# A change to a kernel

A Trainium2 kernel in raw Bass. Each change is traced through the code before it is run; then its result is given, and at the end why.

## The inputs

From the reference program:

~~~python
D_MODEL = 1024
BATCH = 1
SEQ = 128
DEPTH = 2
DEC_BATCH = 1
DEC_SEQ = 512
PAST_LEN = 256
GRID_W = 64
D_MIX = D_MODEL
N_DIFF_HEADS = 4
DIFF_HEAD_DIM = 64
DIFF_V_DIM = 2 * DIFF_HEAD_DIM
D_DIFF_QK = N_DIFF_HEADS * 2 * DIFF_HEAD_DIM
D_DIFF = N_DIFF_HEADS * DIFF_V_DIM
N_MLA_HEADS = 4
MLA_NOPE_DIM = 64
MLA_ROPE_DIM = 32
MLA_V_DIM = 128
Q_LORA = 256
KV_LORA = 128
D_MLA = N_MLA_HEADS * MLA_V_DIM
D_IN_PROJ = 2 * D_DIFF_QK + D_DIFF + Q_LORA + KV_LORA + MLA_ROPE_DIM
D_FF = 2816
N_EXPERTS = 8
TOP_K = 2
D_FF_EXPERT = 1408
N_DENSE = (DEPTH + 1) // 2
N_MOE = DEPTH // 2
ROPE_THETA = 10000.0
RMS_EPS = 1e-6
Q_BLOCK = 128
kernel_name = "hymba_diffmla_diffusion_step"
~~~

The reference program's inputs, by name, type and shape:

~~~text
x_prompt: float32 [1, 128, 1024]
x_sample: float32 [1, 512, 1024]
cache_diff_k: float32 [1, 2, 256, 4, 128]
cache_diff_v: float32 [1, 2, 256, 4, 128]
cache_mla_ckv: float32 [1, 2, 256, 128]
cache_mla_krope: float32 [1, 2, 256, 32]
c: float32 [1, 1024]
c_ctx: float32 [1024]
w_ada: float32 [2, 1024, 6144]
b_ada: float32 [2, 6144]
norm_mix_g: float32 [2, 1024]
norm_ffn_g: float32 [2, 1024]
w_in: float32 [2, 1024, 1952]
mla_q_norm_g: float32 [2, 256]
mla_kv_norm_g: float32 [2, 128]
w_uq: float32 [2, 256, 384]
w_uk: float32 [2, 128, 256]
w_uv: float32 [2, 128, 512]
diff_lq1: float32 [2, 64]
diff_lk1: float32 [2, 64]
diff_lq2: float32 [2, 64]
diff_lk2: float32 [2, 64]
diff_subln_g: float32 [2, 128]
w_o: float32 [2, 1024, 1024]
w_gate: float32 [1, 1024, 2816]
w_up: float32 [1, 1024, 2816]
w_down: float32 [1, 2816, 1024]
router: float32 [1, 1024, 8]
moe_w_gate: float32 [1, 8, 1024, 1408]
moe_w_up: float32 [1, 8, 1024, 1408]
moe_w_down: float32 [1, 8, 1408, 1024]
final_norm_g: float32 [1024]
~~~

## The kernel

This version passes the check below. Parts that the changes do not touch are left out, as marked.

~~~python
import math
from contextlib import ExitStack
import numpy as np
import concourse.bass as bass
from concourse import mybir
P = 128
D_MODEL, KC = 1024, 8
N_LAT, N_PROMPT = 512, 128
T = N_LAT + N_PROMPT
TX = T + 2
TT = T // P
PAST = 256
NKEY = PAST + T
KT = NKEY // P
LAT_KEYS = PAST + N_LAT
DEPTH = 2
HEADS, HD = 4, 64
QL, KVL, ROPE, NOPE = 256, 128, 32, 64
MQK = NOPE + ROPE
D_FF, FC = 2816, 22
NE, D_FFE, FCE = 8, 1408, 11
SLOTS = 17
GRID_W, THETA, EPS = 64, 10000.0, 1e-6
D_SCALE, M_SCALE = HD ** -0.5, MQK ** -0.5
ITEMS = HEADS * TT
N_ITEMS = HEADS * (TT - 1) + 1
def items_before(l, f):
    return (2 * l + f) * N_ITEMS
V_BADA, V_MIX, V_FFN, V_FIN, V_QN, V_KVN, V_SUB = 0, 96, 112, 128, 136, 140, 142
NV = 144
RING, RING_F = 3, 2048
SUBS_KEPT, SUB_F = 2, 1024
TH = T // 2
GAINS_EARLY = 5
FF_HALF = (range(0, 12), range(12, FC))
MRING, PIECE_F = 9, 2048
# ... lines 37 to 48 left out
EPIECES = expert_pieces()
NPC = len(EPIECES)
# ... lines 51 to 83 left out
def rows_at(j):
    return rows_until_down(KC, 0) if j == len(FF_HALF[0]) else rows_until(j)
# ... lines 86 to 114 left out
def plan():
    main, aux = {}, {}
    main_freed, aux_freed = [], []
    def m(label, sem, val):
        main[label] = len(main_freed)
        main_freed.append((sem, val))
    def left_out():
        main[("left out", len(main_freed))] = len(main_freed)
        main_freed.append(main_freed[-3])
    def x(label, sem, val):
        aux[label] = len(aux_freed)
        aux_freed.append((sem, val))
# ... lines 127 to 130 left out
    for l in range(DEPTH):
# ... lines 132 to 168 left out
        if l == 0:
            x(("norm", l, "ffn"), "var_ready", 4 * l + 4)
            for half, js in enumerate(FF_HALF):
# ... lines 172 to 174 left out
                for d in range(KC):
                    m(("down", half, d), "x_upd", 8 + 8 * half + d + 1)
        else:
            x(("logits",), "logits_out", 1)
            m(("token_sq",), "var_ready", 4 * l + 4)
# ... lines 180 to 193 stand in the diff
MAIN, AUX, MAIN_FREED, AUX_FREED = plan()
NO_PRODUCT = {n for label, n in MAIN.items() if label[0] in ("left out", "prompt_scores", "ada0", "kr")}
NOT_COUNTED = {n for label, n in AUX.items() if label[0] in ("ada0", "logits") or label[-1] in ("ckv", "cq")}
def products(label):
    n = MAIN[label]
    return 1 + next(k for k in range(n) if n - 1 - k not in NO_PRODUCT)
# ... lines 200 to 202 left out
def sub_pieces():
    subs, labels = [], []
    n_first = 0
    def add(label, piece, ks, cs, group, sem="main_done"):
        labels.append(label)
        value = {"main_done": MAIN, "aux_done": AUX}[sem][group] + 1 if sem != "down_first" else group
# ... lines 209 to 217 left out
        for half in range(2):
# ... lines 219 to 238 left out
def sub_slots():
    slots, last, latest, shared = [], [], {}, 0
# ... lines 241 to 266 left out
def build(nc, d):
    f32, i32, u32 = mybir.dt.float32, mybir.dt.int32, mybir.dt.uint32
# ... lines 269 to 275 stand in the diff
    w_ada = d["w_ada"].rearrange("l (k p) n -> l p k n", p=P)
    w_in = d["w_in"].rearrange("l (k p) n -> l p k n", p=P)
# ... lines 278 to 285 left out
    with ctx:
        def sb(name, shape, dt=f32):
            return ctx.enter_context(nc.sbuf_tensor(name, shape, dt))
        sems = {}
        def sem(name):
            sems[name] = ctx.enter_context(nc.semaphore(name))
            return sems[name]
        x_t = sb("x_t", [P, KC, T])
# ... lines 294 to 305 left out
        ident, ones, before = sb("ident", [P, P]), sb("ones", [P, P]), sb("before", [P, P])
# ... lines 307 to 316 left out
        silu = sb("silu", [P, 2, KC])
        prompt_tok = sb("prompt_tok", [P, HEADS, P])
        ada_rows_t = sq[:, :, 0:512]
        router_w = sb("router_w", [P, KC, NE])
        lg = sb("lg", [P, TT, NE])
        rt = sb("rt", [P, 8, TT, NE])
# ... lines 323 to 333 stand in the diff
        AR = ATT + 2 * 512 + RING * RING_F + SMALL_W + KC * TX + 2 * SUBS_KEPT * SUB_F
        HT = KC * TX
        zone_at = (nc.sbuf_base + 31) // 32 * 32
        zone = sb("zone", [P, HT + AR])
        h_t = zone[:, 0:HT].rearrange("p (k n) -> p k n", k=KC)[:, :, 0:T]
        arena = zone[:, HT:HT + AR]
        at = [0]
# ... lines 341 to 366 left out
        in_cos = nc.alloc_sbuf_tensor_at("in_cos", [P, RING_F], f32, offset=early_place)
# ... lines 368 to 392 left out
        HJ = len(FF_HALF[0])
# ... lines 394 to 398 left out
        spare = arena[:, h_split_at + (HJ - KC) * T:h_split_at + KC * TX]
# ... lines 400 to 405 left out
        at[0] = 0
        def zcut(n, pat=None, **kw):
            a = zone[:, at[0]:at[0] + n]
            at[0] += n
            return a.rearrange(pat, **kw) if pat else a
        def zsplit(name, shape, dt=f32r):
            n = int(np.prod(shape[1:]))
            a = nc.alloc_sbuf_tensor_at(name, shape, dt, offset=zone_at + 4 * at[0])
            at[0] += n
            return a
        mraw_f32 = zone[:, 0:MRING * PIECE_F]
        mraw = zsplit("mraw", [P, MRING, PIECE_F], f32)
        xg_at, small_at, tok_at = MRING * PIECE_F, HT + ATT + 1024 + RING * RING_F, HT + h_split_at
# ... lines 419 to 421 left out
        htok = zone[:, tok_at:tok_at + TT * D_MODEL].rearrange("p (t n) -> p t n", t=TT)
        assert xg_at + HT <= HT + ATT + 1024 and small_at + 2 * D_MODEL <= tok_at
        assert tok_at + TT * D_MODEL <= HT + sub_at
        onehot = rb[:].rearrange("p (t n) -> p t n", t=TT)
# ... lines 426 to 451 stand in the diff
        def pair(n):
# ... lines 453 to 461 left out
        const_in, small_in, vec_in, cond_gates = sem("const_in"), sem("small_in"), sem("vec_in"), sem("cond_gates")
# ... lines 463 to 466 left out
        layer_w_in, cache_k_in, cache_v_in, cache_c_in = ([sem(f"{n}{l}") for l in range(DEPTH)] for n in
                                                          ("layer_w_in", "cache_k_in", "cache_v_in", "cache_c_in"))
        kr_copied, kr_summed, kr_done, uq_out = (sem(n) for n in ("kr_copied", "kr_summed", "kr_done", "uq_out"))
        main_done, aux_done = sem("main_done"), sem("aux_done")
# ... lines 471 to 475 left out
        sq_ready, sq_used, acc_ready = sem("sq_ready"), sem("sq_used"), sem("acc_ready")
        var_ready, std_ready, xn_ready, h_ready = sem("var_ready"), sem("std_ready"), sem("xn_ready"), sem("h_ready")
        head_sq, hvar_ready, hstd_ready, tok_normed = (sem(n) for n in ("head_sq", "hvar_ready", "hstd_ready", "tok_normed"))
        lora_ready, raw_ready, rot_used, rope_done = (sem(n) for n in ("lora_ready", "raw_ready", "rot_used", "rope_done"))
# ... lines 480 to 485 left out
        x_upd = sem("x_upd")
# ... lines 487 to 493 left out
        htok_scaled, htok_ready = sem("htok_scaled"), sem("htok_ready")
        no_tokens, tokens_out, tokens_in, rows_out = (sem(n) for n in ("no_tokens", "tokens_out", "tokens_in", "rows_out"))
# ... lines 496 to 501 left out
        m_arrived = [sem(f"m_arrived{i}") for i in range(MRING)]
        w_hi_ready, w_split, pc_done = sem("w_hi_ready"), sem("w_split"), sem("pc_done")
        xs_in, esilu_ready, eact_ready = sem("xs_in"), sem("esilu_ready"), sem("eact_ready")
# ... lines 505 to 517 stand in the diff
        def turn_bank(c):
# ... lines 519 to 521 left out
        def pieces_done(s, n):
            return SPLITS + NPC * s + n + 1
# ... lines 524 to 578 left out
        def _(sp):
# ... lines 580 to 626 left out
            def expert_piece(e, n):
# ... lines 628 to 633 left out
                sp.dma_start(dst, src).then_inc(m_arrived[n % MRING], 16)
            sp.wait_ge(mod_rows, 2 * len(MODS))
            for c in range(2):
                sp.dma_start(gate_rows[c].rearrange("(k p) -> p k", p=P), mod[:, 1, 40:48, c], allow_slow_non_contiguous=True).then_inc(cond_gates, 16)
# ... lines 638 to 640 left out
            sp.wait_ge(pv_evac, items_before(DEPTH, 0))
# ... lines 642 to 651 stand in the diff
            for n in range(FREE_EARLY):
                expert_piece(0, n)
            for t in range(TT):
                sp.wait_ge(htok_ready, t + 1)
                sp.dma_start(token_rows[t * P:(t + 1) * P, :], htok[:, t, :]).then_inc(rows_out, 16)
            sp.wait_ge(slots_ready, 1)
            with sp.Fori(0, SLOTS - 1) as s:
                e = expert(s)
                for n in range(MRING, NPC):
                    sp.wait_ge(w_split, NPC * s + n + 1 - MRING)
                    expert_piece(e, n)
                e = expert(s + 1)
                for n in range(MRING):
                    sp.wait_ge(w_split, NPC * s + n + 1 + NPC - MRING)
                    expert_piece(e, n)
            e = expert(SLOTS - 1)
            for n in range(MRING, NPC):
                sp.wait_ge(w_split, NPC * (SLOTS - 1) + n + 1 - MRING)
                expert_piece(e, n)
            sp.wait_ge(w_split, NPC * (SLOTS - 1) + MRING + FIN_SLOT + 1)
# ... lines 672 to 682 stand in the diff
        def _(pool):
            steps_done = [0]
            def link(ins):
                steps_done[0] += 1
                ins.then_inc(pool_step, 1)
                pool.wait_ge(pool_step, steps_done[0])
# ... lines 689 to 701 left out
            def rope_item(l, r):
# ... lines 703 to 709 left out
                nc.gpsimd.tensor_tensor(out[:, 0:N_LAT], out[:, 0:N_LAT], rtmp[:, n % 2, :], ALU.add).then_inc(rope_done, 1)
            for l in range(DEPTH):
# ... lines 712 to 727 left out
                for h in range(HEADS):
# ... lines 729 to 773 stand in the diff
                pool.wait_ge(xs_in, 16 * (s + 1))
# ... lines 775 to 800 stand in the diff
            act.wait_ge(cond_zero, 1)
# ... lines 802 to 806 left out
            def square(l, kind, k, src, view=lambda a: a):
# ... lines 808 to 810 left out
                nc.scalar.activation(view(sq[:, n % 2, :]), src, ACT.Square).then_inc(sq_ready, 1)
# ... lines 812 to 820 left out
            def modulate(n, l, which, split=True, ks=range(KC)):
                for k in ks:
                    act.wait_ge(xn_ready, 8 * n + k + 1)
                    s0 = 0 if which == 0 else 24
                    for c, (a, b) in enumerate(((0, N_LAT), (N_LAT, T))):
                        ins = nc.scalar.activation(h_t[:, k, a:b], h_t[:, k, a:b], ACT.Identity,
                                                   bias=mod[:, l, s0 + k, c:c + 1],
                                                   scale=gain[:, l, which, k, c:c + 1])
# ... lines 829 to 852 left out
            for l in range(DEPTH):
# ... lines 854 to 931 left out
                def attention(f, between, ahead=lambda i: None):
# ... lines 933 to 952 left out
                    def values_out(i):
# ... lines 954 to 967 left out
                        for n, h in enumerate(heads):
                            ins = nc.scalar.activation(m_out(qt)[:, h, :], ps[:, o + P * n:o + P * n + P], ACT.Copy,
                                                       scale=stat[:, HEADS * qt + h, 4:5])
                        ins.then_inc(pv_evac, 1)
                    def squares(i):
                        qt, heads, _ = item(f, i)
                        act.wait_ge(pv_evac, base + i + 1)
                        for h in heads:
                            ins = nc.scalar.activation(sq[:, i % 2, P * h:P * h + P], d_tok[:, qt, h, :], ACT.Square,
                                                       accum_out=stat[:, HEADS * qt + h, 6:7])
# ... lines 978 to 1022 left out
                def turned_hi(f, tt, n):
                    act.wait_ge(o_turned, N_TURN * l + n + 1)
                    nc.scalar.activation(h_hi[:, 4 * f:4 * f + 4, tt * P:(tt + 1) * P],
                                         ps[:, O_AT:O_AT + 512].rearrange("p (h n) -> p h n", h=4), ACT.Copy,
                                         scale=subg[:, l:l + 1] if f == 0 else 1.0).then_inc(o_hi, 1)
# ... lines 1028 to 1068 left out
                if l == 0:
                    for half, js in enumerate(FF_HALF):
# ... lines 1071 to 1088 left out
                        for d_ in range(KC):
# ... lines 1090 to 1092 left out
                            if half:
# ... lines 1094 to 1100 left out
                                if d_ == 0:
                                    nc.scalar.activation(f_hi[:, :, T:TX], mod[:, 1, 0:8, :], ACT.Copy).then_inc(shift_hi, 1)
            act.wait_ge(groups_done, 4 * DEPTH + 4)
            nc.scalar.activation(logits_t[:, 0:TH], ps[:, 3072:3072 + TH], ACT.Copy)
            nc.scalar.activation(logits_t[:, TH:TX], ps[:, 3584:3584 + TX - TH], ACT.Copy).then_inc(logits_out, 1)
# ... lines 1106 to 1109 left out
            for t in range(TT):
                act.wait_ge(main_done, MAIN[("htok", t)] + 1)
                o = 1024 * (MAIN[("htok", t)] % 3)
                nc.scalar.activation(htok[:, t, :], ps[:, o:o + 1024], ACT.Copy, scale=token_rstd[:, t:t + 1]).then_inc(htok_scaled, 1)
# ... lines 1114 to 1133 stand in the diff
                                     ACT.Copy).then_inc(ehi_ready, 1)
            def piece_hi(s, n):
                act.wait_ge(*expert_arrival(s, n))
                act.wait_ge(pc_done, NPC * s + n + 1)
                a = slice(0, piece_size(n % NPC))
                nc.scalar.activation(w_hi[:, n % SPLITS, a], mraw[:, n % MRING, a], ACT.Copy).then_inc(w_hi_ready, 1)
            def expert_hi(s, last):
# ... lines 1141 to 1144 left out
                def silu(c):
                    act.wait_ge(pc_done, pieces_done(s, EPIECE_AT["gate", c, 4]))
# ... lines 1147 to 1150 left out
                def turned(c):
# ... lines 1152 to 1155 left out
                    else:
                        dst, kn = ea_hi[:, BLK[c][0]:BLK[c][1], :], BLK[c][1] - BLK[c][0]
                        act.wait_ge(pc_done, pieces_done(s, -1))
# ... lines 1159 to 1162 left out
                turned(0)
                silu(1)
# ... lines 1165 to 1177 stand in the diff
                turned("xa")
# ... lines 1179 to 1215 stand in the diff
        @block.vector
        def _(dve):
            steps_done = [0]
            def link(ins):
                steps_done[0] += 1
                ins.then_inc(dve_step, 1)
                dve.wait_ge(dve_step, steps_done[0])
# ... lines 1223 to 1234 left out
            def make_gain(l, which, k0=0, k1=KC):
                at = (V_MIX, V_FFN)[which] + 8 * l
# ... lines 1237 to 1332 left out
            def key_rope(l):
                rows = slice(NOPE, MQK)
# ... lines 1335 to 1351 left out
            def query_sum(l):
                dve.wait_ge(rot_used, 9 * l + 9)
                for h in range(HEADS):
                    rows = slice(ROPE * h, ROPE * h + ROPE)
# ... lines 1356 to 1669 left out
            nc.vector.tensor_scalar(token_rstd, ps[:, o:o + T].rearrange("p (t n) -> p t n", n=P)[:, :, 0], 1.0 / D_MODEL, EPS, ALU.mult, ALU.add).then_inc(var_ready, 1)
# ... lines 1671 to 1679 left out
            nc.vector.tensor_tensor(lg[:, TT - 1], lg[:, TT - 1], by_c[:, 1], ALU.add).then_inc(lg_ready, 1)
# ... lines 1681 to 1684 left out
                return a.rearrange("p t e o -> p t (e o)")
# ... lines 1686 to 1691 stand in the diff
            link(nc.vector.tensor_tensor(flat(cmp_b[:]), flat(cmp_b[:]), small[:, 0:64].unsqueeze(1).to_broadcast([P, TT, NE * NE]), ALU.mult))
            link(nc.vector.tensor_tensor(flat(cmp_a[:]), flat(cmp_a[:]), flat(cmp_b[:]), ALU.add))
            link(nc.vector.reduce_sum(rt[:, 1], cmp_a[:], AXX))
            nc.vector.tensor_scalar(rt[:, 4], rt[:, 1], 2.0, None, ALU.is_lt).then_inc(sel_ready, 1)
            link(nc.vector.tensor_scalar(rt[:, 2], rt[:, 1], 0.0, None, ALU.is_equal))
            link(nc.vector.tensor_scalar(rt[:, 3], rt[:, 1], 1.0, None, ALU.is_equal))
            link(nc.vector.reduce_max(rv[:, 0], lg[:], AXX))
            nc.vector.tensor_tensor(rt[:, 0], lg[:], rv[:, 0].unsqueeze(2).to_broadcast([P, TT, NE]), ALU.subtract).then_inc(lmax_ready, 1)
            def step(ins):
                steps_done[0] += 1
                ins.then_inc(dve_step, 1)
                return steps_done[0]
# ... lines 1704 to 1738 left out
            a = step(nc.vector.tensor_tensor(rt[:, 5], rank, cnt[:, 3].unsqueeze(1).to_broadcast(to_all), ALU.add))
            after(b)
            b = step(nc.vector.reciprocal(rv[:, 8], rv[:, 7]))
# ... lines 1742 to 1749 stand in the diff
            after(a)
            nc.vector.tensor_tensor(rv[:, 0], rv[:, 1], rv[:, 2], ALU.min).then_inc(rows_done, 1)
            nc.vector.tensor_copy(rowi[:], rv[:, 1:3]).then_inc(rows_ready, 1)
            def slots_known():
                c17 = cmp_b[:, 0:2].rearrange("p t a b -> p (t a b)")[:, 0:SLOTS * 7].rearrange("p (a b) -> p a b", a=SLOTS)
# ... lines 1755 to 1760 left out
            for t in range(TT):
                nc.vector.tensor_scalar(onehot[:, t], iota, rv[:, 0, t:t + 1], None, ALU.is_equal).then_inc(onehot_ready, 1)
                add_shift(t)
            slots_known()
            def piece_lo(s, n):
                dve.wait_ge(*expert_arrival(s, n))
                dve.wait_ge(w_hi_ready, NPC * s + n + 1)
# ... lines 1768 to 1774 left out
            def expert_lo(s, last):
# ... lines 1776 to 1809 left out
                if last:
                    return
                turned("xa")
                ahead(18, 19)
# ... lines 1814 to 1826 stand in the diff
            piece_lo(0, 1)
# ... lines 1828 to 1870 stand in the diff
            LAT, PRM = slice(0, N_LAT), slice(N_LAT, T)
            def claim_main(label):
                m = MAIN[label]
                if m >= 3:
                    name, val = MAIN_FREED[m - 3]
                    pe.wait_ge(sems[name], val)
                return main_pair(label)
            def claim_aux(label):
                n = AUX[label]
                if n >= 1:
                    name, val = AUX_FREED[n - 1]
                    pe.wait_ge(sems[name], val)
                return AUXP
# ... lines 1884 to 1959 left out
            for l in range(DEPTH):
# ... lines 1961 to 2018 left out
                def key_sums():
                    rows = slice(NOPE, MQK)
# ... lines 2021 to 2283 left out
            for k in range(KC):
                pe.wait_ge(xg_ready, k + 1)
                for half in range(2):
                    g = 3 - half if k == KC - 1 else k % 4
                    wide, last = TH + 2 * half, (4, 5, 7 if half else 6, 3 if half else 7)[g]
# ... lines 2289 to 2324 left out
            nc.tensor.matmul(counts.rearrange("p (r n) -> p r n", r=3), ones[:], sel, start=True, stop=True).then_inc(aux_done, aux_products(("rank",)))
# ... lines 2326 to 2331 left out
            def x_transposes(half):
                bank = turn_bank(("xa", "xb")[half])
                for k in range(4):
# ... lines 2335 to 2358 stand in the diff
                                               htok[:, t, (4 * half + k) * P:(4 * half + k + 1) * P], onehot[:, t, :],
# ... lines 2360 to 2368 stand in the diff
                return nc.tensor.matmul(out, a_hi, b_hi, start=False, stop=stop)
            def expert_products(s, last):
# ... lines 2371 to 2383 left out
                def use(*ns):
                    for n in ns:
# ... lines 2386 to 2403 left out
                        ins.then_inc(pc_done, 1)
# ... lines 2405 to 2416 left out
                if not last:
                    tr("xa")
                use(15, 16)
# ... lines 2420 to 2441 stand in the diff
    rows, cols = (t // GRID_W).astype(np.float32), (t % GRID_W).astype(np.float32)
    def axial(width):
        half = width // 4
        freqs = np.float32(THETA) ** (-np.arange(half, dtype=np.float32) / np.float32(half))
# ... lines 2446 to 2454 left out
    out = {"cos_d": np.concatenate([c, c]), "sin_d": np.concatenate([s, s])}
    c, s = axial(ROPE)
    out["cos_m"], out["sin_m"] = np.tile(c, (HEADS, 1)), np.tile(s, (HEADS, 1))
    out["ident"] = np.eye(P, dtype=np.float32)
# ... lines 2459 to 2465 stand in the diff
_WEIGHTS = ["w_in", "w_uq", "w_uk", "w_uv", "w_o", "w_gate", "w_up", "w_down", "router",
            "moe_w_gate", "moe_w_up", "moe_w_down"]
_OUTS = {"y": (T, D_MODEL), "new_k": (DEPTH, P, HEADS, N_PROMPT), "new_v": (DEPTH, N_PROMPT, HEADS * P),
         "new_ckv": (DEPTH, P, N_PROMPT), "new_kr": (DEPTH, ROPE, N_PROMPT)}
# ... lines 2470 to 2516 left out
~~~

## The check

Each version is built for the chip and then run in the instruction-level simulator with its race detector on. The run must end, and the outputs must be finite and agree with the reference within bounds. A version can fail by a data race, a semaphore race, a deadlock, NaN or inf, wrong values, a read of memory that it has not written, or a refusal by the build. The simulator fills memory that was never written with NaN and refuses most reads of bytes that still belong to an earlier tile.

## Change 1, to the kernel above

~~~diff
--- before.py
+++ after.py
@@ -180,14 +180,12 @@
             m(("token_logits",), "lg_ready", 1)
             for t in range(TT):
                 m(("htok", t), "htok_scaled", t + 1)
+            m(("xtok", 0), "x_copied", 1)
+            left_out()
+            m(("xtok", 1), "x_copied", 2)
             x(("rank",), "onehot_ready", TT)
-            for t in range(TT - 1):
-                if len(main_freed) % 3 == 2:
-                    left_out()
-                m(("xtok", t), "x_turned", t + 1)
             while len(main_freed) % 3 != 2:
                 left_out()
-            x(("xtok", TT - 1), "x_turned", TT)
             for t in range(TT):
                 m(("moe", t), "x_upd", 32 + t + 1)
     return main, aux, main_freed, aux_freed
@@ -269,7 +267,7 @@
     ACT, ALU, AXX = mybir.ActivationFunctionType, mybir.AluOpType, mybir.AxisListType.X
     token_rows = nc.dram_tensor("token_rows", (T, D_MODEL), f32).ap()
     slot_tokens = nc.dram_tensor("slot_tokens", (SLOTS * P, P), i32).ap()
-    yslots = nc.dram_tensor("yslots", ((SLOTS - 1) * P, D_MODEL), f32).ap()
+    yslots = nc.dram_tensor("yslots", ((SLOTS - 1) * P + 1, D_MODEL), f32).ap()
     gate_rows = nc.dram_tensor("gate_rows", (2, D_MODEL), f32).ap()
     shift_rows = nc.dram_tensor("shift_rows", (2, D_MODEL), f32).ap()
     silu_rows = nc.dram_tensor("silu_rows", (2, P, KC), f32).ap()
@@ -323,11 +321,12 @@
         rv = sb("rv", [P, 12, TT])
         cnt = sb("cnt", [P, 4, NE])
         rowi, row_at = sb("rowi", [P, 2, TT], u32), sb("row_at", [P, 2, TT], u32)
-        rw = sb("rw", [P, 9, TT])
+        rw = sb("rw", [P, 6, TT])
         eps_t, sums = sb("eps_t", [P, 3]), sb("sums", [P, 2, TT])
         slot_e = sb("slot_e", [P, SLOTS])
         slot_i = sb("slot_i", [P, SLOTS], i32)
-        token_of = sb("token_of", [P, 16], i32)
+        token_of, slot_info = sb("token_of", [P, 16], i32), sb("slot_info", [P, 16], i32)
+        slot_weight = slot_info[:].bitcast(f32)[:, 1:2]
         token_i = nc.alloc_sbuf_tensor_at("token_i", [P, TT, P], i32, offset=sq_place + 4 * T)
         SMALL_W = 2 * 384 + 256 + 512 + KC * ROPE + T
         ATT = 4 * NKEY + 4 * T + 4 * NKEY + NKEY + 2 * T + NKEY + 4 * LAT_KEYS + 2 * LAT_KEYS
@@ -426,26 +425,25 @@
         token_rstd, router32 = rv[:, 11], cond32[:, :, 0:NE]
         w_hi = zsplit("w_hi", [P, SPLITS, PIECE_F])
         w_lo = zsplit("w_lo", [P, SPLITS, PIECE_F])
-        xs_at = at[0]
-        xs_hi, xs_lo = zsplit("xs_hi", [P, KC, P]), zsplit("xs_lo", [P, KC, P])
+        xs_hi = zsplit("xs_hi", [P, KC, P])
         ea_hi, ea_lo = zsplit("ea_hi", [P, FCE, P]), zsplit("ea_lo", [P, FCE, P])
         xs = zcut(D_MODEL)
         eact = zcut(D_FFE)
         esil = zcut(2 * 512, "p (s n) -> p s n", s=2)
+        assert at[0] >= tok_at + TT * D_MODEL
+        xs_lo = zsplit("xs_lo", [P, KC, P])
+        spare = zcut(D_MODEL)
+        second_at = at[0]
         ybuf = zcut(D_MODEL)
-        spare = zcut(D_MODEL)
+        token_line = [token_i, nc.alloc_sbuf_tensor_at("token_i2", [P, TT, P], i32, offset=zone_at + 4 * second_at)]
         assert at[0] <= HT + AR
-        FIN_SLOT = 5
+        FIN_SLOT, X_ROWS = 2, 2
         fin_row = mraw_f32[:, FIN_SLOT * PIECE_F:FIN_SLOT * PIECE_F + D_MODEL]
-        def picked(t, c):
-            if t == 0:
-                return xs if c else spare
-            return mraw_f32[:, D_MODEL * (2 * t - 2 + c):D_MODEL * (2 * t - 1 + c)]
-        gate_row = [in_cos[:, c * D_MODEL:(c + 1) * D_MODEL] for c in range(2)]
+        slot_gate = in_cos[:, 0:D_MODEL]
+        def picked(t):
+            return (in_cos[:, D_MODEL:2 * D_MODEL], spare, xs)[t] if t < X_ROWS + 1 else mraw_f32[:, D_MODEL * (t - 3):D_MODEL * (t - 2)]
         iota_row, hot_part, hot = sq[:, 0, 0:P], sq[:, 0, P:2 * P], sq[:, 1].rearrange("p (t n) -> p t n", t=TT)
         hot_t = rb[:]
-        def x_tok(t):
-            return x_t[:, :, t * P:(t + 1) * P]
         def as_blocks(row):
             return row.rearrange("p (k n) -> p k n", k=KC)
         ps = ctx.enter_context(nc.psum_tensor("ps", [P, 8 * 512], f32))
@@ -505,13 +503,13 @@
         etr_done, ehi_ready, etr_evac, y_evac, y_stored = (sem(n) for n in ("etr_done", "ehi_ready", "etr_evac", "y_evac", "y_stored"))
         y_left = sem("y_left")
         gathered = [sem(f"gathered{i}") for i in range(TT)]
-        x_turned, rows_in, weights_ready = (sem(n) for n in ("x_turned", "rows_in", "weights_ready"))
+        gates_in, rows_in, weights_ready = (sem(n) for n in ("gates_in", "rows_in", "weights_ready"))
+        y_gated, x_copied = sem("y_gated"), sem("x_copied")
         hot_ready, hot_turned, hot_out, row_at_ready = (sem(n) for n in ("hot_ready", "hot_turned", "hot_out", "row_at_ready"))
-        first_weighed, both_weighed, y_half, first_half = (sem(n) for n in ("first_weighed", "both_weighed", "y_half", "first_half"))
+        info_in, first_row_half = sem("info_in"), sem("first_row_half")
         y_out, kv_out = sem("y_out"), sem("kv_out")
         dve_step, pool_step = sem("dve_step"), sem("pool_step")
         FREE_EARLY = -(-HT // PIECE_F)
-        X_FIRST = 2
         shift_for = [shift_row[t // (TT - 1)] for t in range(TT)]
         G_EACT, G_ETR = len(CHUNKS), 5
         TR_OF = {0: 0, 1: 1, 2: 2, "xa": 3, "xb": 4}
@@ -642,10 +640,6 @@
             sp.wait_ge(kv_out, 16 * 4 * DEPTH)
             for c in range(2):
                 sp.dma_start(shift_row[c], shift_rows[c].partition_broadcast(P)).then_inc(shift_rows_moved, 16)
-            sp.wait_ge(rope_done, 9 * DEPTH)
-            sp.wait_ge(cond_gates, 48)
-            for c in range(2):
-                sp.dma_start(gate_row[c], gate_rows[c].partition_broadcast(P)).then_inc(rows_in, 16)
             for n in range(FREE_EARLY, MRING):
                 expert_piece(0, n)
             sp.wait_ge(main_done, MAIN[("o", 1, KC - 1)] + 1)
@@ -672,11 +666,10 @@
             sp.dma_start(fin_row, d["fin"]).then_inc(rows_in, 16)
             for t in range(TT - 1):
                 sp.wait_ge(h_ready, 8 * 2 + t + 1)
-                sp.dma_start(as_blocks(d["y"][t * P:(t + 1) * P, :]), x_tok(t)).then_inc(y_out, 16)
+                sp.dma_start(d["y"][t * P:(t + 1) * P, :], picked(t)).then_inc(y_out, 16)
             for half in range(2):
                 sp.wait_ge(h_ready, 8 * 2 + TT + half)
-                sp.dma_start(d["y"][T - P:T, 512 * half:512 * half + 512].rearrange("p (k n) -> p k n", k=4),
-                             x_tok(TT - 1)[:, 4 * half:4 * half + 4]).then_inc(y_out, 16)
+                sp.dma_start(d["y"][T - P:T, 512 * half:512 * half + 512], picked(TT - 1)[:, 512 * half:512 * half + 512]).then_inc(y_out, 16)
             sp.wait_ge(y_out, 16 * (TT + 1))
             sp.wait_ge(kv_out, 16 * 4 * DEPTH)
         @block.gpsimd
@@ -729,45 +722,51 @@
                     nc.gpsimd.tensor_copy(q_t[NOPE:MQK, h, N_LAT:T], raw_m[ROPE * h:ROPE * h + ROPE, N_LAT:T]).then_inc(prompt_q, 1)
                 if l == 0:
                     pool.dma_start(slot_tokens, d["no_tokens"]).then_inc(no_tokens, 16)
+                    pool.dma_start(yslots[(SLOTS - 1) * P:(SLOTS - 1) * P + 1, :], d["zero_row"]).then_inc(no_tokens, 16)
             pool.wait_ge(w_used, 8 * (len(ADA_FIRST) + len(ADA_PAIRS)))
             pool.wait_ge(prompt_q, HEADS * DEPTH)
             nc.gpsimd.tensor_copy(router32, router_w[:]).then_inc(router_ready, 1)
             pool.wait_ge(acc_ready, 4)
-            pool.dma_start(token_i[:], d["token_i"]).then_inc(no_tokens, 16)
+            for c in range(2):
+                pool.dma_start(token_line[c][:], d["token_i"]).then_inc(no_tokens, 16)
             pool.wait_ge(rows_ready, 1)
-            pool.wait_ge(no_tokens, 32)
+            pool.wait_ge(no_tokens, 64)
             for t in range(TT):
                 for c in range(2):
                     pool.indirect_dma_start(
                         out=slot_tokens, out_offset=bass.IndirectOffsetOnAxis(ap=rowi[:, c, t:t + 1], axis=0),
-                        in_=token_i[:, t, :], in_offset=None).then_inc(tokens_out, 16)
+                        in_=token_line[c][:, t, :], in_offset=None).then_inc(tokens_out, 16)
             pool.wait_ge(tokens_out, 16 * 2 * TT)
             def slot_tokens_in(at):
                 pool.dma_start(token_of[:], slot_tokens[at, 0:16]).then_inc(tokens_in, 16)
             def slot_x():
                 pool.indirect_dma_start(out=xs, out_offset=None, in_=token_rows,
                                         in_offset=bass.IndirectOffsetOnAxis(ap=token_of[:, 0:1], axis=0)).then_inc(xs_in, 16)
+            def slot_info_in(s):
+                pool.dma_start(slot_info[:], slot_tokens[bass.ds(s * P, P), 0:16]).then_inc(info_in, 16)
+            def slot_gate_in(s):
+                pool.wait_ge(info_in, 16 * (s + 1))
+                pool.indirect_dma_start(out=slot_gate, out_offset=None, in_=gate_rows,
+                                        in_offset=bass.IndirectOffsetOnAxis(ap=slot_info[:, 2:3], axis=0)).then_inc(gates_in, 16)
             slot_tokens_in(slice(P, 2 * P))
+            slot_info_in(0)
             pool.wait_ge(tokens_in, 16)
             pool.wait_ge(rows_out, 16 * TT)
             pool.wait_ge(etr_done, 2)
             slot_x()
+            pool.wait_ge(rope_done, 9 * DEPTH)
+            pool.wait_ge(cond_gates, 48)
+            slot_gate_in(0)
             pool.drain().then_inc(y_left, 1)
             pool.wait_ge(weights_ready, 1)
-            rows, in_last, local, keep, step = rv[:, 1:3], rw[:, 0:2], rw[:, 2:4], rw[:, 4:6], rw[:, 6:9]
-            link(nc.gpsimd.tensor_scalar(in_last, rows, float(P * (SLOTS - 1)), None, ALU.is_ge))
-            link(nc.gpsimd.tensor_scalar(local, rows, -float(P * (SLOTS - 1)), None, ALU.add))
-            link(nc.gpsimd.tensor_scalar(keep, in_last, -1.0, 1.0, ALU.mult, ALU.add))
-            nc.gpsimd.tensor_tensor(keep, keep, rv[:, 9:11], ALU.mult)
-            link(nc.gpsimd.tensor_tensor(step[:, 2], rv[:, 2], rv[:, 1], ALU.subtract))
-            for c in range(2):
-                link(nc.gpsimd.tensor_tensor(step[:, c], step[:, 2], in_last[:, c], ALU.mult))
-                link(nc.gpsimd.tensor_tensor(step[:, c], rows[:, c], step[:, c], (ALU.add, ALU.subtract)[c]))
-            nc.gpsimd.tensor_copy(row_at[:], step[:, 0:2])
+            rows, local, at = rv[:, 1:3], rw[:, 0:2], rw[:, 2:4]
+            nc.gpsimd.tensor_scalar(local, rows, -float(P * (SLOTS - 1)), None, ALU.add)
+            link(nc.gpsimd.tensor_scalar(at, rows, float(P * (SLOTS - 1)), None, ALU.min))
+            nc.gpsimd.tensor_copy(row_at[:], at)
             pool.drain().then_inc(row_at_ready, 1)
             for t in range(TT):
-                link(nc.gpsimd.tensor_scalar(hot[:, t], iota_row, local[:, 0, t:t + 1], rv[:, 9, t:t + 1], ALU.is_equal, ALU.mult))
-                link(nc.gpsimd.tensor_scalar(hot_part, iota_row, local[:, 1, t:t + 1], rv[:, 10, t:t + 1], ALU.is_equal, ALU.mult))
+                nc.gpsimd.tensor_scalar(hot[:, t], iota_row, local[:, 0, t:t + 1], None, ALU.is_equal)
+                link(nc.gpsimd.tensor_scalar(hot_part, iota_row, local[:, 1, t:t + 1], None, ALU.is_equal))
                 link(nc.gpsimd.tensor_tensor(hot[:, t], hot[:, t], hot_part, ALU.add))
             pool.drain().then_inc(hot_ready, 1)
             with pool.Fori(0, SLOTS - 2) as s:
@@ -775,26 +774,43 @@
                 slot_tokens_in(bass.ds((s + 2) * P, P))
                 pool.wait_ge(y_evac, s + 2)
                 pool.dma_start(yslots[bass.ds(s * P, P), :], ybuf).then_inc(y_stored, 16)
+                slot_info_in(s + 1)
                 pool.wait_ge(etr_done, 2 + G_ETR + 5 * s + TR_OF["xb"] + 1)
                 pool.wait_ge(tokens_in, 16 * (s + 2))
                 pool.wait_ge(y_stored, 16 * (s + 1))
                 pool.sem_inc(y_left, 1)
                 slot_x()
+                slot_gate_in(s + 1)
             s = SLOTS - 2
             pool.wait_ge(y_evac, s + 2)
             pool.dma_start(yslots[s * P:(s + 1) * P, :], ybuf).then_inc(y_stored, 16)
+            slot_info_in(SLOTS - 1)
             pool.wait_ge(y_stored, 16 * (s + 1))
             pool.sem_inc(y_left, 1)
+            slot_gate_in(SLOTS - 1)
             pool.wait_ge(xs_in, 16 * (SLOTS - 1))
             pool.wait_ge(row_at_ready, 1)
             pool.wait_ge(etr_done, 2 + G_ETR + 5 * (SLOTS - 2) + TR_OF["xb"] + 1)
-            for t in range(TT):
-                if t:
-                    pool.wait_ge(w_split, NPC * (SLOTS - 1) + MRING + t)
-                for c in range(2):
-                    pool.indirect_dma_start(
-                        out=picked(t, c), out_offset=None, in_=yslots,
-                        in_offset=bass.IndirectOffsetOnAxis(ap=row_at[:, c, t:t + 1], axis=0)).then_inc(gathered[t], 16)
+            def rows_at(c, t):
+                return bass.IndirectOffsetOnAxis(ap=row_at[:, c, t:t + 1], axis=0)
+            def rows_in_place(t):
+                pool.indirect_dma_start(out=picked(t), out_offset=None, in_=yslots, in_offset=rows_at(0, t)).then_inc(gathered[t], 16)
+            def rows_added(c, t):
+                if c:
+                    pool.wait_ge(gathered[t], 16)
+                pool.indirect_dma_start(out=picked(t), out_offset=None, in_=yslots, in_offset=rows_at(c, t),
+                                        compute_op=ALU.add).then_inc(gathered[t], 16)
+            pool.wait_ge(x_copied, X_ROWS)
+            for t in range(X_ROWS):
+                rows_added(0, t)
+            rows_in_place(X_ROWS)
+            for t in range(X_ROWS + 1):
+                rows_added(1, t)
+            pool.wait_ge(w_split, NPC * (SLOTS - 1) + MRING + 1)
+            for t in range(X_ROWS + 1, TT):
+                rows_in_place(t)
+            for t in range(X_ROWS + 1, TT):
+                rows_added(1, t)
         @block.scalar
         def _(act):
             act.wait_ge(cond_gates, 16)
@@ -1114,20 +1130,14 @@
                 if t == 2:
                     act.wait_ge(lmax_ready, 1)
                     nc.scalar.activation(rt[:, 0], rt[:, 0], ACT.Exp).then_inc(lexp_ready, 1)
-            def x_copied(t):
-                if t < TT - 1:
-                    act.wait_ge(main_done, MAIN[("xtok", t)] + 1)
-                    o = 1024 * (MAIN[("xtok", t)] % 3)
-                else:
-                    act.wait_ge(aux_done, AUX[("xtok", t)] + 1)
-                    o = 3072
-                nc.scalar.activation(x_tok(t), as_blocks(ps[:, o:o + 1024]), ACT.Copy).then_inc(x_turned, 1)
             act.wait_ge(htok_scaled, TT - 1)
             nc.scalar.activation(ps[:, 2048:3072].rearrange("p (k n) -> p k n", k=KC), ident[:].unsqueeze(1).to_broadcast([P, KC, P]),
                                  ACT.Copy, scale=0.0).then_inc(first_zero, 1)
-            x_copied(0)
-            for t in range(1, X_FIRST):
-                x_copied(t)
+            act.wait_ge(rope_done, 9 * DEPTH)
+            for t in range(X_ROWS):
+                act.wait_ge(main_done, MAIN[("xtok", t)] + 1)
+                o = 1024 * (MAIN[("xtok", t)] % 3)
+                nc.scalar.activation(picked(t), ps[:, o:o + 1024], ACT.Copy).then_inc(x_copied, 1)
             def tr_hi(dst, bank, n, kn):
                 act.wait_ge(etr_done, n)
                 nc.scalar.activation(dst, ps[:, 512 * bank:512 * bank + kn * P].rearrange("p (k n) -> p k n", k=kn),
@@ -1165,13 +1175,8 @@
                 ahead(9, 10, 11, 12)
                 turned(1)
                 silu(2)
-                if last:
-                    act.wait_ge(row_at_ready, 1)
-                    weigh_first(0)
                 ahead(13, 14, 15, 16)
                 turned(2)
-                if last:
-                    weigh_first(1)
                 ahead(17)
                 if last:
                     return
@@ -1179,37 +1184,21 @@
                 ahead(18, 19)
                 turned("xb")
                 ahead(20)
-            def weigh_first(t):
-                act.wait_ge(gathered[t], 32)
-                nc.scalar.activation(picked(t, 0), picked(t, 0), ACT.Copy, scale=rw[:, 4, t:t + 1]).then_inc(first_weighed, 1)
             for n in range(SPLITS):
                 piece_hi(0, n)
-                if n + X_FIRST < TT - 1:
-                    x_copied(n + X_FIRST)
             for half in range(2):
                 tr_hi(xs_hi[:, 4 * half:4 * half + 4, :], turn_bank(("xa", "xb")[half]), half + 1, 4)
-            x_copied(TT - 1)
             act.wait_ge(rows_out, 16 * TT)
             with act.Fori(0, SLOTS - 1) as s:
                 expert_hi(s, False)
             expert_hi(SLOTS - 1, True)
             act.wait_ge(hot_turned, 1)
             nc.scalar.activation(hot_t, ps[:, 1024:1024 + T], ACT.Copy).then_inc(hot_out, 1)
-            def last_rows(half):
-                act.wait_ge(pc_done, pieces_done(SLOTS - 1, NPC - 2 + half))
-                act.wait_ge(y_left, SLOTS)
-                nc.scalar.activation(ybuf[:, 512 * half:512 * half + 512], ps[:, 3072 + 512 * half:3584 + 512 * half],
-                                     ACT.Copy).then_inc(y_half, 1)
-            weigh_first(2)
-            weigh_first(3)
-            last_rows(0)
-            weigh_first(4)
-            last_rows(1)
             act.wait_ge(ones_ready, 2)
             nc.scalar.activation(eps_t[:, 1:2], eps_t[:, 0:1], ACT.Sqrt)
             for t in range(TT):
                 act.wait_ge(x_upd, 32 + t + 1)
-                nc.scalar.activation(as_blocks(picked(t, 0)), x_tok(t), ACT.Square, accum_out=sums[:, 0, t:t + 1]).then_inc(sq_ready, 1)
+                nc.scalar.activation(eact[:, 0:D_MODEL], picked(t), ACT.Square, accum_out=sums[:, 0, t:t + 1]).then_inc(sq_ready, 1)
                 act.wait_ge(sq_ready, sq_at(DEPTH, "fin", 0) + t + 1)
                 nc.scalar.activation(sums[:, 1, t:t + 1], sums[:, 0, t:t + 1], ACT.Sqrt, bias=eps_t[:, 0:1],
                                      scale=1.0 / D_MODEL).then_inc(std_ready, 1)
@@ -1686,6 +1675,10 @@
             def add_shift(t):
                 dve.wait_ge(htok_scaled, t + 1)
                 dve.wait_ge(shift_rows_moved, 64)
+                if t == 0:
+                    nc.vector.tensor_tensor(htok[:, 0, 0:512], htok[:, 0, 0:512], shift_for[0][:, 0:512], ALU.add).then_inc(first_row_half, 1)
+                    nc.vector.tensor_tensor(htok[:, 0, 512:1024], htok[:, 0, 512:1024], shift_for[0][:, 512:1024], ALU.add).then_inc(htok_ready, 1)
+                    return
                 nc.vector.tensor_tensor(htok[:, t, :], htok[:, t, :], shift_for[t], ALU.add).then_inc(htok_ready, 1)
             link(nc.vector.tensor_tensor(cmp_a[:], by_o, by_e, ALU.is_gt))
             link(nc.vector.tensor_tensor(cmp_b[:], by_o, by_e, ALU.is_equal))
@@ -1742,8 +1735,9 @@
             after(a)
             by_place = [step(nc.vector.tensor_tensor(part[c], rt[:, 2 + c], rt[:, 5], ALU.mult)) for c in range(2)]
             after(b)
+            dve.wait_ge(no_tokens, 64)
             for c in range(2):
-                step(nc.vector.tensor_tensor(rv[:, 9 + c], rv[:, 5 + c], rv[:, 8], ALU.mult))
+                step(nc.vector.tensor_tensor(token_line[c][:].bitcast(f32)[:, :, 1], rv[:, 5 + c], rv[:, 8], ALU.mult))
             for c in range(2):
                 after(by_place[c])
                 a = step(nc.vector.reduce_sum(rv[:, 1 + c], part[c], AXX))
@@ -1814,13 +1808,13 @@
                 turned("xb")
                 dve.wait_ge(pc_done, pieces_done(s, NPC - 1))
                 dve.wait_ge(y_left, s + 1)
-                nc.vector.tensor_copy(ybuf, ps[:, 3072:4096]).then_inc(y_evac, 1)
+                dve.wait_ge(gates_in, 16 * (s + 1))
+                nc.vector.scalar_tensor_tensor(ybuf, ps[:, 3072:4096], slot_weight, slot_gate, ALU.mult, ALU.mult).then_inc(y_evac, 1)
             nc.vector.drain().then_inc(eact_ready, G_EACT)
             nc.vector.drain().then_inc(y_evac, 1)
             nc.vector.tensor_copy(iota_row, iota)
             piece_lo(0, 0)
             nc.vector.drain().then_inc(weights_ready, 1)
-            dve.wait_ge(rows_out, 16 * TT)
             for half in range(2):
                 a = slice(4 * half, 4 * half + 4)
                 tr_lo(xs_lo[:, a, :], xs_hi[:, a, :], turn_bank(("xa", "xb")[half]), half + 1, 4)
@@ -1828,43 +1822,33 @@
             with dve.Fori(0, SLOTS - 1) as s:
                 expert_lo(s, False)
             expert_lo(SLOTS - 1, True)
-            def weigh_both(t):
-                dve.wait_ge(first_weighed, t + 1)
-                nc.vector.scalar_tensor_tensor(picked(t, 0), picked(t, 1), rw[:, 5, t:t + 1], picked(t, 0),
-                                               ALU.mult, ALU.add).then_inc(both_weighed, 1)
-            for t in range(TT):
-                weigh_both(t)
+            for half in range(2):
+                a = slice(512 * half, 512 * half + 512)
+                dve.wait_ge(pc_done, pieces_done(SLOTS - 1, NPC - 2 + half))
+                dve.wait_ge(y_left, SLOTS)
+                dve.wait_ge(gates_in, 16 * SLOTS)
+                nc.vector.scalar_tensor_tensor(ybuf[:, a], ps[:, 3072:4096][:, a], slot_weight, slot_gate[:, a],
+                                               ALU.mult, ALU.mult).then_inc(y_gated, 1)
             def update(t):
                 o = 1024 * (MAIN[("moe", t)] % 3)
+                dve.wait_ge(gathered[t], 32)
+                dve.wait_ge(main_done, MAIN[("moe", t)] + 1)
+                nc.vector.tensor_tensor(picked(t), ps[:, o:o + 1024], picked(t), ALU.add).then_inc(x_upd, 1)
+            def last_norm(t):
                 if t == 0:
-                    dve.wait_ge(rows_in, 48)
-                    dve.wait_ge(both_weighed, 1)
-                    dve.wait_ge(first_half, 1)
-                    for half in range(2):
-                        a = slice(512 * half, 512 * half + 512)
-                        if half:
-                            dve.wait_ge(main_done, MAIN[("moe", t)] + 1)
-                        link(nc.vector.tensor_tensor(picked(t, 1)[:, a], ps[:, o:o + 1024][:, a], gate_row[0][:, a], ALU.mult))
-                        ins = nc.vector.tensor_tensor(x_tok(t)[:, 4 * half:4 * half + 4], x_tok(t)[:, 4 * half:4 * half + 4],
-                                                      as_blocks(picked(t, 1))[:, 4 * half:4 * half + 4], ALU.add)
-                    ins.then_inc(x_upd, 1)
-                    return
-                dve.wait_ge(main_done, MAIN[("moe", t)] + 1)
-                dve.wait_ge(both_weighed, t + 1)
-                link(nc.vector.tensor_tensor(picked(t, 1), ps[:, o:o + 1024], gate_row[t // (TT - 1)], ALU.mult))
-                nc.vector.tensor_tensor(x_tok(t), x_tok(t), as_blocks(picked(t, 1)), ALU.add).then_inc(x_upd, 1)
-            def last_norm(t):
+                    dve.wait_ge(rows_in, 16)
                 dve.wait_ge(std_ready, 4 * DEPTH + t + 1)
                 link(nc.vector.reciprocal(sums[:, 1, t:t + 1], sums[:, 1, t:t + 1]))
                 parts = 2 if t == TT - 1 else 1
+                w = D_MODEL // parts
                 for n in range(parts):
-                    a = slice(KC // parts * n, KC // parts * (n + 1))
-                    nc.vector.scalar_tensor_tensor(x_tok(t)[:, a], x_tok(t)[:, a], sums[:, 1, t:t + 1], as_blocks(fin_row)[:, a],
+                    a = slice(w * n, w * n + w)
+                    nc.vector.scalar_tensor_tensor(picked(t)[:, a], picked(t)[:, a], sums[:, 1, t:t + 1], fin_row[:, a],
                                                    ALU.mult, ALU.mult).then_inc(h_ready, 1)
-            for t in range(TT):
+            update(0)
+            for t in range(1, TT):
                 update(t)
-                if t:
-                    last_norm(t - 1)
+                last_norm(t - 1)
             last_norm(TT - 1)
         @block.tensor
         def _(pe):
@@ -2335,24 +2319,20 @@
                     ins = nc.tensor.transpose(ps[:, 512 * bank + k * P:512 * bank + (k + 1) * P],
                                               xs[:, (4 * half + k) * P:(4 * half + k + 1) * P], ident[:])
                 return ins
-            def x_turn(t):
-                if t < TT - 1:
-                    claim_main(("xtok", t))
-                    o, done, by = 1024 * (MAIN[("xtok", t)] % 3), main_done, products(("xtok", t))
-                else:
-                    claim_aux(("xtok", t))
-                    pe.wait_ge(w_split, 1)
-                    o, done, by = 3072, aux_done, 1
+            for t in range(X_ROWS):
+                claim_main(("xtok", t))
+                o = 1024 * (MAIN[("xtok", t)] % 3)
                 for k in range(KC):
                     ins = nc.tensor.transpose(ps[:, o + k * P:o + (k + 1) * P], x_t[:, k, t * P:(t + 1) * P], ident[:])
-                ins.then_inc(done, by)
-            for t in range(X_FIRST):
-                x_turn(t)
+                ins.then_inc(main_done, 1)
             pe.wait_ge(first_zero, 1)
             for t in range(TT):
-                pe.wait_ge(htok_ready, t + 1)
                 pe.wait_ge(onehot_ready, t + 1)
                 for half in range(2):
+                    if t or half:
+                        pe.wait_ge(htok_ready, t + 1)
+                    else:
+                        pe.wait_ge(first_row_half, 1)
                     bank = turn_bank(("xa", "xb")[half])
                     for k in range(4):
                         ins = nc.tensor.matmul(ps[:, 512 * bank + k * P:512 * bank + (k + 1) * P],
@@ -2360,9 +2340,6 @@
                                                start=t == 0 and k == 0, stop=t == TT - 1 and k == 3)
                     if t == TT - 1:
                         ins.then_inc(etr_done, (1, 1 + G_ETR)[half])
-                if t + X_FIRST < TT - 1:
-                    x_turn(t + X_FIRST)
-            x_turn(TT - 1)
             def split_product(out, a_hi, a_lo, b_hi, b_lo, start, stop):
                 nc.tensor.matmul(out, a_lo, b_hi, start=start, stop=False)
                 nc.tensor.matmul(out, a_hi, b_lo, start=False, stop=False)
@@ -2420,22 +2397,22 @@
                 if not last:
                     tr("xb")
                 use(17)
+            pe.wait_ge(x_copied, X_ROWS)
             with pe.Fori(0, SLOTS - 1) as s:
                 expert_products(s, False)
             expert_products(SLOTS - 1, True)
-            pe.wait_ge(hot_out, 1)
             for t in range(TT):
-                pe.wait_ge(both_weighed, t + 1)
                 claim_main(("moe", t))
                 o = 1024 * (MAIN[("moe", t)] % 3)
+                if t >= X_ROWS:
+                    for k in range(KC):
+                        nc.tensor.matmul(ps[:, o + k * P:o + (k + 1) * P], x_t[:, k, t * P:(t + 1) * P], ident[:], start=k % 4 == 0, stop=False, is_transpose=True)
+                if t == 0:
+                    pe.wait_ge(hot_out, 1)
                 for half in range(2):
-                    nc.tensor.matmul(ps[:, o + 512 * half:o + 512 * half + 512], ident[:], picked(t, 0)[:, 512 * half:512 * half + 512],
-                                     start=True, stop=False)
-                    pe.wait_ge(y_half, half + 1)
+                    pe.wait_ge(y_gated, half + 1)
                     ins = nc.tensor.matmul(ps[:, o + 512 * half:o + 512 * half + 512], hot_t[:, t * P:(t + 1) * P],
-                                           ybuf[:, 512 * half:512 * half + 512], start=False, stop=True)
-                    if t == 0 and half == 0:
-                        ins.then_inc(first_half, 1)
+                                           ybuf[:, 512 * half:512 * half + 512], start=t < X_ROWS, stop=True)
                 ins.then_inc(main_done, products(("moe", t)))
 def constants():
     t = np.arange(N_LAT)
@@ -2459,7 +2436,9 @@
     out["before"] = np.triu(np.ones((P, P), np.float32), 1)
     small = np.concatenate([np.tril(np.ones((NE, NE)), -1).ravel(), np.r_[-1, np.arange(1, TT) * P], np.arange(SLOTS) * P])
     group = np.tile(np.eye(32), (4, 1))
-    out["token_i"] = np.broadcast_to(np.arange(T, dtype=np.int32).reshape(TT, P).T[:, :, None], (P, TT, P))
+    token = np.arange(T, dtype=np.int32).reshape(TT, P).T[:, :, None]
+    out["token_i"] = np.where(np.arange(P) == 2, token // N_LAT, token).astype(np.int32)
+    out["zero_row"] = np.zeros((1, D_MODEL), np.float32)
     out["no_tokens"] = np.zeros((SLOTS * P, P), np.int32)
     out["small"] = np.concatenate([np.broadcast_to(small, (P, small.size)), group], axis=1).astype(np.float32)
     return out
~~~

### Trace

1. The diff, hunk by hunk.
- `plan()`: main order becomes htok 0..4, xtok 0, a left-out, xtok 1, left-outs to residue 2, then moe 0..4. The aux xtok is gone.
- `yslots` gains a row, `rw` shrinks to 6 planes, and `slot_info`/`slot_weight` appear.
- The zone is re-cut: `xs_lo`, `spare` and `ybuf` follow `esil`, with a second token line over `ybuf`. `picked(t)` has one row per t, and `slot_gate` is half of `in_cos`.
- New semaphores: `gates_in`, `x_copied`, `info_in`, `first_row_half`, `y_gated`.
- SP: gate rows are no longer loaded and y comes from `picked`.
- Pool: zero row, two token lines, per-slot info and gate gathers, clamped row indices, accumulating gathers.
- ACT: two x copies; weighing and last rows are removed.
- DVE: weight goes into the token line, gate is applied at evacuation, plus new `update` and `last_norm`.
- PE: two x transposes early, and x transposed inside moe for t >= 2.
- Constants: `token_i` column 2 and `zero_row`.

2. Main slots and PSUM pairs. ACT zeroes `ps[:, 2048:3072]` (pair 2) after `htok_scaled` reaches TT-1 = 4, which fits htok 3 in pair 2. With relative numbers, htok 3 = 2, htok 4 = 3, xtok 0 = 4 (pair 1), left out = 5 (pair 2), xtok 1 = 6 (pair 0), left out = 7, moe 0 = 8 (pair 2). Frees: moe 0 looks at entry 5, a copy of htok 3's; moe 1 at `x_copied` 2; moe 2 at entry 7, a copy of xtok 0's. Bank reuse is coherent.

3. Does `main_done` still count as the waits expect? ACT waits `main_done, MAIN[("xtok", t)] + 1`. A left-out entry has no instruction of its own. `NO_PRODUCT` contains every label whose first item is "left out", and `products(label)` returns 1 plus the run of such entries just before the label, so the next real product pays for the skipped one. The removed `x_turn` used `products(("xtok", t))` for main entries. The new loop has `ins.then_inc(main_done, 1)` for both rows.

4. Numbers for that, relative to the same base. After htok 4 (entry 3) the count is 4. xtok 0 is entry 4; `products` gives 1, the code adds 1, the count is 5, and ACT's wait for 5 passes. xtok 1 is entry 6 with left-out entry 5 before it; `products` would give 2. The code adds 1, so the count is 6. ACT waits for 7. The `left_out()` between the two is unconditional, so this does not depend on the residue chosen in step 2.

5. Can a later increment supply the missing one? After the x transposes PE does the one-hot products, which signal `etr_done`, and then meets `pe.wait_ge(x_copied, X_ROWS)` with X_ROWS = 2 before the expert loop. ACT's second copy is what brings `x_copied` to 2, and ACT is stuck before it. The next printed `main_done` increment is moe 0's, after the expert loop and therefore behind that wait. The printed part of the one-hot loop has none, and the remaining left-out PE lines define the expert functions called after the wait. PE waits for ACT, ACT waits for PE.

6. Could the count carry a surplus from earlier? Earlier left-outs are covered by the same helper, and htok waits use the same `MAIN + 1` convention. A surplus would let earlier evacuations pass before their product, which the check of the base version would expose. No surplus is supported.

7. The remaining places. DMA counts: `no_tokens` receives slot_tokens, zero row and two token lines, 4 × 16 = 64, and both DVE and Pool wait for 64. `gates_in` and `info_in` each get one DMA for slot 0, fifteen in the loop (s+1 = 1..15) and one for slot 16, matching `16 * SLOTS`. `y_left` gets 1 + 15 + 1 = 17 = SLOTS.

8. Is `slot_info` overwritten while DVE still reads the weight? `slot_info_in(s + 1)` follows `pool.wait_ge(y_evac, s + 2)`, and the initial drain gives 1, so slot s has been evacuated. The gate gather for s also finished, since DVE waited on `gates_in` first. Closed.

9. Is the token line read before the weight is in it? DVE's weight steps precede the `reduce_sum` steps; `after(a)` waits on the later step number, and `rows_ready` comes after that. Pool scatters only after `rows_ready`. `ybuf`, which overlays the second line, is written after `y_left` 1, itself after `tokens_out` completed. Closed.

10. Rows clamped to 2048 hit the new zero row, whose index is (SLOTS-1)*128 = 2048. The accumulating gathers go out on Pool, where the Trainium skill's DMA page places accumulation, and each second one waits `gathered[t], 16`, as that page asks for two accumulates on the same bytes. Rows 0 and 1 accumulate only after `x_copied`.

11. moe for t >= 2: fp32 transposes with `start=k % 4 == 0`, one start per bank, then `hot_t` with start False. The Trainium skill's PSUM page says an fp32 transpose did set the written bits, so the later matmul should add onto x. `hot_out` is waited at t = 0, before pair 1 (where `hot_t` was read) is rewritten at t = 2. No fault found there.

12. DVE's removed wait on `rows_out`: does anything now write over htok while it is stored? The assert `at[0] >= tok_at + TT * D_MODEL` puts `xs_lo` past htok. ACT still waits `rows_out, 16 * TT` before its expert loop. The writes to `esil` and `eact` appear to lie behind ACT's SiLU, but those lines are left out.

13. `rows_in` now has one 16 from `fin_row`, and the wait is 16. `FIN_SLOT` 2 does not meet `picked(3)` or `picked(4)`, which lie in ring slot 0.

14. Weighing. The certain fault is the missing increment for the left-out entry before xtok 1: ACT waits for a value one above what PE has posted, and PE waits on `x_copied` 2 before anything could raise it. It holds on every schedule and comes before the expert loop. No race or build refusal was found ahead of it. The forecast is a hang, with PE, ACT and then the other engines stalled.

Verdict before the run: it deadlocks (chance of passing: 3 in 100).

### Result

The version deadlocked.

~~~text
DeadlockException: Deadlock detected!
simulate(): machine quiescent with 10 timeline(s) still parked — deadlock:
  Core 0: ACT waits for PE, PE waits for ACT.
  The program has branches, so an instruction said to be still to come may never run.
  Core 0: ACT is stuck at I-2620 (Activation, kernel.py:1140): main_done (Sem126) is 153 and must be >= 154. PE I-13871 (Matmult, kernel.py:2414) would add 2, but comes 504 instructions after I-13265, where PE is stuck; 4 more instructions would add to it.
  Core 0: PE is stuck at I-13265 (RegisterMove, just after kernel.py:2338): x_copied (Sem244) is 1 and must be >= 2. ACT I-2620 (Activation, kernel.py:1140) would add 1, but ACT is stuck at it.
  Core 0: SP is stuck at I-13935 (FusedRegOps, just before kernel.py:632): w_split (Sem224) is 0 and must be >= 1. DVE I-5099 (TensorTensor, kernel.py:1763) would add 1, but DVE is stuck at it; 35 more instructions would add to it.
  Core 0: PL is stuck at I-895 (TensorScalarPtr, kernel.py:763): weights_ready (Sem242) is 0 and must be >= 1. DVE I-5100 (Drain, just before kernel.py:1767) would add 1, but comes 1 instruction after I-5099, where DVE is stuck.
  Core 0: DVE is stuck at I-
~~~

## Trying a fix

Steps 3 to 5 found this fault: main_done stands at 153 where ACT at I-2620 needs 154, because the left-out entry before xtok 1 is never paid, and x_copied stays at 1. Restoring the products count, which the removed x_turn used, supplies it at its source.

~~~diff
--- before.py
+++ after.py
@@ -2325,5 +2325,5 @@
                 for k in range(KC):
                     ins = nc.tensor.transpose(ps[:, o + k * P:o + (k + 1) * P], x_t[:, k, t * P:(t + 1) * P], ident[:])
-                ins.then_inc(main_done, 1)
+                ins.then_inc(main_done, products(("xtok", t)))
             pe.wait_ge(first_zero, 1)
             for t in range(TT):
~~~

products gives 1 for xtok 0 and 2 for xtok 1, so main_done reaches 154 and both copies run; moe 0 then pays its own left-out entry. The expert loop and the gathers now run for the first time. The unproven places are the re-cut zone, picked(0) inside in_cos, the accumulating gathers and the transposes that matmuls add onto, so a second fault remains possible. Chance of passing: 72 in 100.

The patched version passed the check.

The pass confirms that restoring the label's own count cures the fault; it adds no wait, gives up nothing of the change and was not run on a chip. Of the forecast's "The expert loop and the gathers now run for the first time", the gathers of slot 0 are an exception: `slot_x()` and `slot_gate_in(0)` stand before Pool's wait on `weights_ready`, where the failing run had already arrived.

## Why change 1 failed

A left-out main entry has no instruction, so the next real product must add its share to `main_done`. The rule comes from the code's own counting: `products(label)` adds one for each such entry just before the label, and the waits are computed from the plan index. Before the change, `x_turn` used it for main entries. On a chip (not run) the semaphores would hold the same counts, so the two engines would wait on each other there too.

The trace in hindsight. Steps 3 to 5 decided it, and they hold: the unconditional left-out entry, the constant increment, and PE's wait on `x_copied`. The message's count settles the doubt of step 6 about a surplus. Step 5 took left-out expert lines as lying behind the wait; the message's next increment, 504 instructions later, bears that out. Step 12 rested partly on left-out lines. The trace named no second fault, and none showed: the patched version keeps the constructions of steps 7 to 13 unchanged, and its pass speaks for them in the simulator alone.

To carry over. When a change rewrites the products of a plan that reserves slots for left-out entries, recount the semaphore for each product after such an entry: a fixed increment of 1 falls short of a wait computed from the plan index.
